# A change to a kernel

A Trainium2 kernel in raw Bass. Each change is traced through the code before it is run; then its result is given, and at the end why.

## The inputs

From the reference program:

~~~python
D_MODEL = 1024
BATCH = 1
SEQ = 512
DEPTH = 2
CHUNK = 64
HEAD_DIM = 64
ATTN_WIDTH = D_MODEL // 2
N_Q_HEADS = ATTN_WIDTH // HEAD_DIM
N_KV_HEADS = 2
GQA_GROUP = N_Q_HEADS // N_KV_HEADS
WINDOW = 128
WINDOW_CHUNKS = WINDOW // CHUNK
POOL_WIDTH = D_MODEL - ATTN_WIDTH
POOL_WINDOWS = (2, 4, 8, 16)
N_POOL_GROUPS = len(POOL_WINDOWS)
POOL_GROUP_WIDTH = POOL_WIDTH // N_POOL_GROUPS
NUM_BUCKETS = 32
MAX_DISTANCE = 128
D_FF = (8 * D_MODEL + 3 * 256 - 1) // (3 * 256) * 256
IN_WIDTH = N_Q_HEADS * HEAD_DIM + 2 * N_KV_HEADS * HEAD_DIM + POOL_WIDTH
EPS = 1e-6
NEG = -1e30
kernel_name = "hybrid_swa_sink_pool_trunk"
_drawn_inputs = setup_inputs
def setup_inputs(seed: int = 0) -> dict:
    key = jax.random.key(seed)
    ks = jax.random.split(key, 14)
    f = jnp.float32
    nrm = lambda k, shape, s: jax.random.normal(k, shape, f) * s
    return {
        "x": nrm(ks[0], (BATCH, SEQ, D_MODEL), 1.0),
        "w_in": nrm(ks[1], (DEPTH, D_MODEL, IN_WIDTH), D_MODEL ** -0.5),
        "w_o": nrm(ks[2], (DEPTH, D_MODEL, D_MODEL), D_MODEL ** -0.5),
        "attn_sink": nrm(ks[3], (DEPTH, N_Q_HEADS), 0.5),
        "rel_bias": nrm(ks[4], (NUM_BUCKETS, N_Q_HEADS), 0.5),
        "pool_w": nrm(ks[5], (DEPTH, N_POOL_GROUPS, POOL_GROUP_WIDTH, POOL_GROUP_WIDTH), POOL_GROUP_WIDTH ** -0.5),
        "pool_scale": 1.0 + nrm(ks[6], (DEPTH, POOL_WIDTH), 0.05),
        "norm_mix": 1.0 + nrm(ks[7], (DEPTH, D_MODEL), 0.05),
        "norm_ffn": 1.0 + nrm(ks[8], (DEPTH, D_MODEL), 0.05),
        "w_gate": nrm(ks[9], (DEPTH, D_MODEL, D_FF), D_MODEL ** -0.5),
        "w_up": nrm(ks[10], (DEPTH, D_MODEL, D_FF), D_MODEL ** -0.5),
        "w_down": nrm(ks[11], (DEPTH, D_FF, D_MODEL), D_FF ** -0.5),
        "norm_final": 1.0 + nrm(ks[12], (D_MODEL,), 0.05),
    }
def setup_inputs(seed=0):
    import zlib
    import numpy as np
    out = dict(_drawn_inputs(seed))
    spreads = {}
    factors = {'attn_sink': 8.0}
    for name, (base, spread) in spreads.items():
        noise = np.random.default_rng([zlib.crc32(name.encode()), seed]).standard_normal(out[name].shape)
        drawn = base * np.exp(spread * noise) if base else spread * noise
        out[name] = __import__('jax').numpy.asarray(drawn.astype(out[name].dtype))
    for name, factor in factors.items():
        out[name] = (out[name] * factor).astype(out[name].dtype)
    return out
~~~

## The kernel

This version passes the check below. Parts that the changes do not touch are left out, as marked.

~~~python
from contextlib import ExitStack
import numpy as np
import concourse.bass as bass
from concourse import mybir
F32 = mybir.dt.float32
F32R = mybir.dt.float32r
ALU = mybir.AluOpType
ACT = mybir.ActivationFunctionType
AX_X = mybir.AxisListType.X
P = 128
S = 512
D = 1024
L = 2
KT = D // P
CH = 64
NC = S // CH
HD = 64
NQ = 8
WIN = 128
NB = 32
POOL_W = (2, 4, 8, 16)
NG = len(POOL_W)
PAD = 16
FF = 2816
FT = FF // P
FH = FT // 2
IN_W = 1280
EPS = 1e-6
NEG = -1e30
REL = CH + WIN - 1
NT = NQ // 2
# ... lines 32 to 34 left out
FREE = 2
def bucket_table():
    rel = np.arange(REL) - (WIN - 1)
    half, exact = NB // 2, NB // 4
# ... lines 39 to 42 left out
    return (np.arange(NB)[:, None] == b[None, :]).astype(np.float32)
def pool_counts():
    t = np.arange(1, PAD + 1, dtype=np.float32)
    return (np.float32(1) / np.minimum(t[None, :], np.array(POOL_W, np.float32)[:, None])).astype(np.float32)
def build(nc, x, w_in, w_o, attn_sink, rel_bias, pool_w, pool_scale, norm_mix, norm_ffn,
          w_gate, w_up, w_down, norm_final, onehot, inv_counts, identity, out):
    ctx = ExitStack()
    with ctx:
        def sb(name, shape, dt=F32):
            return ctx.enter_context(nc.sbuf_tensor(name, shape, dt))
        def sem(name):
            return ctx.enter_context(nc.semaphore(name))
        ctx.enter_context(nc.allow_non_contiguous_dma(reason="small parameters, once"))
        xT = sb("xT", [P, KT, S])
        x_hi = sb("x_hi", [P, KT, S], F32R)
        x_lo = sb("x_lo", [P, KT, S], F32R)
        a_hi = sb("a_hi", [P, FH, S], F32R)
        a_lo = sb("a_lo", [P, FH, S], F32R)
        raw = sb("raw", [P, 2, FH * P])
        w_hi = sb("w_hi", [P, 2, FH * P], F32R)
        w_lo = sb("w_lo", [P, 2, FH * P], F32R)
        square = sb("square", [P, 2, S])
        square_sum = sb("square_sum", [P, S])
# ... lines 66 to 72 stand in the diff
        x_tok = work[:, 0:S // P * D].rearrange("p (t d) -> p t d", d=D)
        gate, sig, silu, act = (work[:, i * S:(i + 1) * S] for i in range(4))
        qT = work[:, 0:NT * S].rearrange("p (c t q) -> p c t q", t=NT, q=CH)
        score = work[:, NT * S:(NT + 2) * S].rearrange("p (c j k) -> p c j k", j=NT, k=WIN)
        prob = work[:, (NT + 2) * S:(NT + 2 + N_PROB) * S].rearrange("p (c j k) -> p c j k", j=NT, k=WIN)
        kT = sb("kT", [P, CH + S])
        vT = sb("vT", [P, CH + S])
        v_band = sb("v_band", [P, NC, P])
        bias = sb("bias", [P, NT, WIN])
        bias_first = sb("bias_first", [P, NT, WIN])
        probT = sb("probT", [P, 2, S])
        neg_max = sb("neg_max", [P, NC, NT])
        row_max = sb("row_max", [P, NC, NT])
        sink_arg = sb("sink_arg", [P, NC, NT])
        sink_exp = sb("sink_exp", [P, NC, NT])
        row_sum = sb("row_sum", [P, NC, NT])
        denom = sb("denom", [P, NC, NT])
        inv_denom = sb("inv_denom", [P, NC, NT])
        pool_in = sb("pool_in", [P, PAD + S])
        win_a = sb("win_a", [P, PAD + S])
# ... lines 93 to 96 left out
        ident = sb("ident", [P, P])
        eps = sb("eps", [P, 1])
        onehot_sb = sb("onehot_sb", [NB, REL])
        rel_sb = sb("rel_sb", [NB, NQ])
        rel_cols = sb("rel_cols", [NB, NQ, CH])
        bias_rows = sb("bias_rows", [P, NT, REL])
        inv_cnt = sb("inv_cnt", [P, NG, PAD])
        N_MIX = L * KT
        N_GAINS = (2 * L + 1) * KT
        N_COLS = N_GAINS + L * NG
        mix_rows = sb("mix_rows", [N_MIX, P])
        param_rows = sb("param_rows", [N_COLS - N_MIX, P])
        param_cols = sb("param_cols", [P, N_COLS])
        gains = param_cols[:, 0:N_GAINS]
        scales = param_cols[:, N_GAINS:N_COLS]
        pool_w_sb = sb("pool_w_sb", [P, L, NG, P])
        sinks = sb("sinks", [P, L, NQ])
        sink_rows = sb("sink_rows", [P, L, NT])
        neg_sink = sb("neg_sink", [P, L, NT])
        pool_wl = sb("pool_wl", [P, NG, P])
        bias_dram = nc.dram_tensor("bias_scratch", (P * NT * REL,), F32)
        def bank(name):
            return ctx.enter_context(nc.psum_tensor(name, [P, S], F32))
        acc = [bank("acc0"), bank("acc1")]
        ps_norm = bank("ps_norm")
        ps_pair = ctx.enter_context(nc.psum_tensor("ps_pair", [P, 2, S], F32))
        ps_score = [ps_pair[:, 0, :], ps_pair[:, 1, :]]
# ... lines 124 to 129 stand in the diff
        ident_loaded = sem("ident_loaded")
        mix_rows_loaded = sem("mix_rows_loaded")
        rows_loaded = sem("rows_loaded")
        bias_params_loaded = sem("bias_params_loaded")
# ... lines 134 to 139 stand in the diff
        bias_rows_psum = sem("bias_rows_psum")
        bias_rows_ready = sem("bias_rows_ready")
        bias_stored = sem("bias_stored")
        bias_loaded = sem("bias_loaded")
        x_turned = sem("x_turned")
        waits_passed = sem("waits_passed")
        loaded = [sem("loaded0"), sem("loaded1")]
        hi_split = sem("hi_split")
        lo_split = sem("lo_split")
        unit_done = sem("unit_done")
        acc_read = sem("acc_read")
        x_updated = sem("x_updated")
        x_hi_ready = sem("x_hi_ready")
        x_split = sem("x_split")
        squared = sem("squared")
        square_added = sem("square_added")
        sum_ready = sem("sum_ready")
        rms_ready = sem("rms_ready")
        rstd_ready = sem("rstd_ready")
# ... lines 159 to 198 left out
        assert sum(IN_DMAS[1::2]) == slot_before_o
        N_PARAMS = 3
        GROUPS = tuple(reversed(range(NG)))
        POOL_U = U_IN - NG
# ... lines 203 to 205 left out
        DIFF_STEP = (4, 6, 7, 8)
# ... lines 207 to 211 left out
        def ds1(i):
            return i if isinstance(i, int) else bass.ds(i, 1)
        def column(t, i):
            return t[:, i:i + 1] if isinstance(i, int) else t[:, bass.ds(i, 1)]
        early_acc = [ps_probT, ps_o]
        def apart(e):
            e.sem_inc(waits_passed, 1)
        def load_x(e, i):
            cols = slice(i * D // 4, (i + 1) * D // 4)
            e.dma_start(x_tok[:, :, cols], x[0].rearrange("(t p) d -> p t d", p=P)[:, :, cols]).then_inc(x_loaded[i], 16)
# ... lines 222 to 226 left out
        def _(sp):
            def load(n, slot, tiles, pairs):
                sp.wait_ge(hi_split, n + 1)
                sp.wait_ge(lo_split, n + 1)
                apart(sp)
                for dst, src in pairs:
                    sp.dma_start(dst, src).then_inc(loaded[slot], 16)
# ... lines 234 to 237 left out
            with sp.Fori(0, L) as l:
                w_l = w_in[bass.ds(l, 1)].rearrange("o (k p) n -> p (o k) n", p=P)
# ... lines 240 to 251 left out
                w_l = w_o[bass.ds(l, 1)]
                with sp.Fori(0, U_O // 2) as i:
                    for s in range(2):
                        v = slot_view(s, KT)
                        cols = bass.ds(i * (2 * P) + s * P, P)
# ... lines 257 to 259 left out
                        pairs += [(v[:, NT:KT, :], w_l[:, NT * P:D, cols].rearrange("o (t p) n -> p (o t) n", p=P))]
                        load(l * UL + i * 2 + (O0 + s), s, KT, pairs)
                for half in range(2):
                    with sp.Fori(0, FH) as f:
                        for s, w in enumerate((w_gate, w_up)):
                            src = w[bass.ds(l, 1), :, bass.ds(f * P + half * FH * P, P)]
                            load(l * UL + f * 2 + (F0[half] + s), s, KT,
                                 [(slot_view(s, KT), src.rearrange("o (k p) n -> p (o k) n", p=P))])
                    with sp.Fori(0, U_DN // 2) as i:
                        for s in range(2):
                            src = w_down[bass.ds(l, 1), half * FH * P:(half + 1) * FH * P,
                                         bass.ds(i * (2 * P) + s * P, P)]
                            load(l * UL + i * 2 + (D0[half] + s), s, FH,
                                 [(slot_view(s, FH), src.rearrange("o (k p) n -> p (o k) n", p=P))])
            for h in range(2):
                for tt in range(S // P):
                    sp.wait_ge(y_tok[tt % 2], h * S // P // 2 + tt // 2 + 1)
                    sp.dma_start(out[0, tt * P:(tt + 1) * P, h * S:(h + 1) * S],
                                 x_tok[:, tt, h * S:(h + 1) * S]).then_inc(out_stored, 16)
# ... lines 279 to 284 stand in the diff
                load_x(a, i)
            for at, src in ((0, norm_ffn.rearrange("l (k p) -> (l k) p", p=P)),
                            (N_MIX, norm_final.rearrange("(k p) -> k p", p=P)),
                            (N_GAINS - N_MIX, pool_scale.rearrange("l (g e) -> (l g) e", e=P))):
# ... lines 289 to 299 stand in the diff
                a.activation(w_hi[:, slot, 0:tiles * P], raw[:, slot, 0:tiles * P], ACT.Copy).then_inc(hi_split, 1)
            def x_post(event, tile, gain_row):
                a.activation(x_hi[:, ds1(tile), :], xT[:, ds1(tile), :], ACT.Copy,
                             scale=column(gains, gain_row * KT + tile)).then_inc(x_hi_ready, 1)
            def x_square(event, tile, slot):
                n = event * KT + tile
                a.wait_ge(square_added, n + 1)
                apart(a)
                a.activation(square[:, slot, :], xT[:, ds1(tile), :], ACT.Square).then_inc(squared, 1)
            def root(event):
                a.wait_ge(sum_ready, event + 1)
                a.activation(rms[:, :], ps_norm[:, :], ACT.Sqrt, scale=1.0 / D, bias=eps[:, 0:1]).then_inc(rms_ready, 1)
            a.wait_ge(const_set, 1)
            a.wait_ge(cols_ready, 1)
            def first_hi(k):
                a.wait_ge(x_updated, k + 1)
# ... lines 316 to 327 stand in the diff
            a.dma_start(bias_dram.ap().rearrange("(p n) -> p n", p=P),
                        bias_rows[:, :, :].rearrange("p j n -> p (j n)")).then_inc(bias_stored, 16)
# ... lines 330 to 341 stand in the diff
                def next_in(u):
                    split_hi(n0 + u, u % 2, KT, lc + sum(IN_DMAS[u % 2:u + 1:2]))
# ... lines 344 to 349 stand in the diff
                    n = l * NC + c
                    a.wait_ge(neg_max_ready, n + 1)
                    if c >= N_PROB:
                        a.wait_ge(probs_turned, n + 1 - N_PROB)
                    for j in range(NT):
                        a.activation(prob[:, c % N_PROB, j, :], score[:, c % 2, j, :], ACT.Exp,
                                     bias=neg_max[:, c, j:j + 1], accum_out=row_sum[:, c, j:j + 1])
                    a.wait_ge(sink_arg_ready, n + 1)
                    a.activation(sink_exp[:, c, :], sink_arg[:, c, :], ACT.Exp).then_inc(probs_ready, 1)
                def probs_out(c):
                    n = l * NC + c
                    a.wait_ge(probs_turned, n + 1)
                    if c >= 2:
                        a.wait_ge(heads_done, n - 1)
                    a.activation(probT[:, c % 2, :], ps_probT[:, :], ACT.Copy).then_inc(probT_ready, 1)
                def heads_out(c):
                    n = l * NC + c
                    a.wait_ge(heads_done, n + 1)
                    a.activation(a_hi[:, 0:NT, c * CH:(c + 1) * CH],
                                 ps_o[:, 0:NT * CH].rearrange("p (t q) -> p t q", t=NT), ACT.Copy).then_inc(heads_hi, 1)
                def pool_out(i):
                    a.wait_ge(pool_mapped, l * NG + i + 1)
                    apart(a)
                    a.activation(a_hi[:, NT + GROUPS[i], :], ps_pool[:, :], ACT.Copy,
                                 scale=column(scales, l * NG + GROUPS[i])).then_inc(pool_hi, 1)
# ... lines 375 to 389 left out
                def o_pair(i, last):
                    for s in range(2):
                        if last:
# ... lines 393 to 395 left out
                        a.wait_ge(acc_read, n0 + i * 2 + (O0 + s + 1 + FREE))
# ... lines 397 to 404 left out
                def glu_pair(half, f, split_next, last=False):
                    before = slot_before_ffn + half * U_FFN // 2
                    at = n0 + f * 2 + (F0[half] + 2)
                    def split(s):
                        split_hi(at + s, s, FH if last else KT, lc + f + (before + 2))
                    if split_next:
                        split(0)
                    a.wait_ge(acc_read, at + (FREE - 1))
                    a.activation(sig, gate, ACT.Sigmoid).then_inc(sig_ready, 1)
                    if split_next and not last:
                        split(1)
                    a.wait_ge(acc_read, at + FREE)
                    a.activation(a_hi[:, ds1(f), :], act, ACT.Copy).then_inc(act_hi, 1)
                    if split_next and last:
                        split(1)
                def down_pair(half, i, last):
                    before = slot_before_ffn + half * U_FFN // 2 + FH
                    for s in range(2):
                        if not last:
# ... lines 424 to 428 left out
                        if half == 1:
                            a.wait_ge(acc_read, n0 + i * 2 + (D0[half] + s + 1 + FREE))
                            x_post(l * 2 + 2, i * 2 + s, l + 1)
                            x_square(l * 2 + 2, i * 2 + s, s)
                def down(half):
                    with a.Fori(0, U_DN // 2 - 1) as i:
                        down_pair(half, i, False)
                    down_pair(half, U_DN // 2 - 1, True)
                for half in range(2):
                    if half == 0:
                        glu_pair(0, 0, False)
                    with a.Fori(1 - half, FH - 1) as f:
                        glu_pair(half, f, True)
                    glu_pair(half, FH - 1, True, last=True)
                    if half == 0:
                        down(0)
                with a.If(l < L - 1):
                    down(1)
            n0 = (L - 1) * UL
            for u in range(U_DN):
# ... lines 449 to 455 stand in the diff
            a.activation(rms_tok[:, :], ps_norm[:, 0:S // P], ACT.Sqrt, scale=1.0 / D, bias=eps[:, 0:1]).then_inc(token_rms, 1)
            a.wait_ge(token_rstd, 1)
            for h in range(2):
                for tt in range(1, S // P, 2):
                    a.wait_ge(y_turned, h * S // P + tt + 1)
                    a.activation(x_tok[:, tt, h * S:(h + 1) * S], y_banks[h][tt], ACT.Copy,
                                 scale=rstd_tok[:, tt:tt + 1]).then_inc(y_tok[1], 1)
# ... lines 463 to 478 stand in the diff
                                w_hi[:, slot, 0:tiles * P].bitcast(F32), ALU.subtract).then_inc(lo_split, 1)
            def add_square(event, tile, slot):
                n = event * KT + tile
                p.wait_ge(squared, n + 1)
                p.wait_ge(square_added, n + FREE)
                p.tensor_tensor(square_sum[:, :], square_sum[:, :], square[:, slot, :], ALU.add).then_inc(square_added, 1)
            def add_first_squares(event):
                if not isinstance(event, int) or event:
                    p.wait_ge(sum_ready, event)
# ... lines 488 to 495 stand in the diff
            for k in range(2, KT):
                add_square(0, k, k % 2)
            with p.Fori(0, L) as l:
                n0 = l * UL
                for u in range(2, POOL_U + 2):
                    split_lo(n0 + u, u % 2, KT)
                ws = l * WINDOW_STEPS
                def window(i, e):
                    if e == 1:
                        p.wait_ge(pairs_summed, l * NG + i + 1)
                    else:
                        p.wait_ge(window_step, ws + sum(GROUPS[:i]) + e - 1)
                    src, dst = (win_a, win_b)[(e - 1) % 2], (win_a, win_b)[e % 2]
                    p.tensor_tensor(dst[:, PAD:PAD + S], src[:, PAD:PAD + S], src[:, PAD - (1 << e):PAD + S - (1 << e)],
                                    ALU.add).then_inc(window_step, 1)
                def scale_probs(c):
                    n = l * NC + c
                    p.wait_ge(inv_denom_ready, n + 1)
                    p.tensor_tensor(prob[:, c % N_PROB, :, :], prob[:, c % N_PROB, :, :],
                                    inv_denom[:, c, :].unsqueeze(2).to_broadcast([P, NT, WIN]), ALU.mult).then_inc(probs_scaled, 1)
# ... lines 516 to 522 left out
                split_lo(n0 + POOL_U + 2 + NG - 1, 1, KT)
# ... lines 524 to 535 left out
                def glu_pair(half, f, last):
                    for s in range(2):
                        split_lo(n0 + f * 2 + (F0[half] + 2 + s), s, FH if last else KT)
                def down_pair(half, i, last):
                    for s in range(2):
                        split_lo(n0 + i * 2 + (D0[half] + 2 + s), s, KT if last else FH)
                        if half == 1:
                            if last:
# ... lines 544 to 548 left out
                    with p.Fori(1, U_DN // 2 - 1) as i:
                        down_pair(half, i, False)
                    down_pair(half, U_DN // 2 - 1, True)
                for half in range(2):
                    with p.Fori(0, FH - 1) as f:
                        glu_pair(half, f, False)
                    glu_pair(half, FH - 1, True)
                    if half == 0:
                        down(0)
                with p.If(l < L - 1):
                    down(1)
            for u in range(U_DN - 1):
                if u + FREE < U_DN:
                    split_lo((L - 1) * UL + D0[1] + 2 + u, u % 2, FH)
                if u == 1:
                    add_first_squares(2 * L)
                elif u > 1:
                    add_square(2 * L, u, u % 2)
        @block.tensor
        def _(pe):
# ... lines 569 to 592 stand in the diff
            def unit(n, slot, tiles, hi, lo, ready=None, order=None, part=None, bank=None, read_to=None):
                order = order or list(range(tiles))
                lo_k, hi_k = part or (0, tiles)
                bank = acc[slot] if bank is None else bank
                if lo_k == 0:
                    unit_waits(n, read_to)
                for at in range(lo_k, hi_k):
                    k = order[at]
                    if ready:
                        ready(k)
                    cols = slice(k * P, (k + 1) * P)
                    terms = ((w_hi, hi), (w_hi, lo), (w_lo, hi))
                    for m, (w, r) in enumerate(terms):
                        mm = pe.matmul(bank[:, :], w[:, slot, cols], r[:, k, :],
                                       start=(at == 0 and m == 0), stop=(at == tiles - 1 and m == 2))
                if hi_k == tiles:
                    mm.then_inc(unit_done, 1)
            def first_pairs(n, event, sum_in):
                x_ready = lambda k: pe.wait_ge(x_split, event * KT + k + 1)
                for i in range(4):
                    for part in ((0, KT // 2), (KT // 2, KT)):
                        unit(n + i, i % 2, KT, x_hi, x_lo, part=part, ready=None if i else x_ready,
                             bank=early_acc[i] if i < 2 else None, read_to=n + i - 4 if i >= 2 else None)
                        if i == sum_in and part[0] == 0:
# ... lines 617 to 622 stand in the diff
                    def ready(k):
                        pe.wait_ge(act_split, l * (2 * FH) + half * FH + k + 1)
                    for s in range(2):
                        unit(l * UL + i * 2 + (D0[half] + s), s, FH, a_hi, a_lo, ready=ready if first and s == 0 else None)
                down_pair(0, True)
                with pe.Fori(1, U_DN // 2) as i:
                    down_pair(i, False)
            with pe.Fori(0, L) as l:
# ... lines 631 to 637 stand in the diff
                mm.then_inc(v_turned, 1)
                for u in range(4, POOL_U):
                    unit(n0 + u, u % 2, KT, x_hi, x_lo)
                def scores(c):
                    n = l * NC + c
                    if c == 0:
                        pe.wait_ge(acc_read, n0 + (U_IN - NG + FREE))
                        pe.wait_ge(v_band_ready, l + 1)
                    else:
                        pe.wait_ge(scores_biased, n)
                    for j in range(NT):
                        g, t = j // 2, 2 * (j % 2)
                        part = slice(g * HD, (g + 1) * HD)
                        mm = pe.matmul(ps_score[g][:, (j % 2) * WIN:(j % 2 + 1) * WIN], qT[part, c, t:t + 2, :].rearrange("d t q -> d (t q)"),
                                       kT[part, c * CH:c * CH + WIN], start=True, stop=True)
                    mm.then_inc(scores_done, 1)
                def turn_probs(c):
                    n = l * NC + c
                    pe.wait_ge(probs_scaled, n + 1)
                    if c:
                        pe.wait_ge(probT_ready, n)
                    for j in range(NT):
                        mm = pe.transpose(ps_probT[:, j * P:(j + 1) * P], prob[:, c % N_PROB, j, :], ident[:, :])
                    mm.then_inc(probs_turned, 1)
                def values(c):
# ... lines 663 to 666 left out
                    for g in range(2):
                        mm = pe.matmul(ps_o[g * HD:(g + 1) * HD, 0:2 * P], v_band[:, c, g * HD:(g + 1) * HD],
                                       probT[:, c % 2, g * 2 * P:(g + 1) * 2 * P], start=True, stop=True)
                    mm.then_inc(heads_done, 1)
                def map_pool(i):
                    n = l * NG + i
# ... lines 673 to 677 left out
                    pe.matmul(ps_pool[:, :], pool_wl[:, GROUPS[i], :], pool_d[:, :], start=True, stop=True).then_inc(pool_mapped, 1)
                def pool_ready(k):
                    if k >= NT:
                        pe.wait_ge(pool_split, l * NG + GROUPS.index(k - NT) + 1)
# ... lines 682 to 709 left out
                for s in range(2):
                    if s == 1:
                        o_part(1, (3, 4))
                    for t in range(NT):
                        for w in (w_hi, w_lo):
                            pe.matmul(acc[s][:, :], w[:, s, t * P:(t + 1) * P], a_hi[:, t, :], start=False, stop=False)
                    if s == 0:
                        pe.wait_ge(heads_split, l * NC + NC)
                    for t in range(NT):
                        mm = pe.matmul(acc[s][:, :], w_hi[:, s, t * P:(t + 1) * P], a_lo[:, t, :], start=False, stop=(t == NT - 1))
                    mm.then_inc(unit_done, 1)
# ... lines 721 to 735 left out
                with pe.If(l < L - 1):
                    down(l, 1)
            down(L - 1, 1)
            def turn_y(h, tt):
                for k in range(KT // 2):
                    mm = pe.transpose(y_banks[h][tt][:, k * P:(k + 1) * P],
                                      xT[:, h * KT // 2 + k, tt * P:(tt + 1) * P], ident[:, :])
                mm.then_inc(y_turned, 1)
            pe.wait_ge(y_ready, KT // 2)
            for tt in range(S // P):
                turn_y(0, tt)
            pe.wait_ge(square_added, 2 * L * KT + KT - 1 + FREE)
            pe.wait_ge(squared, 2 * L * KT + KT)
            for t in range(S // P):
                pe.matmul(ps_norm[:, t:t + 1], square_sum[:, t * P:(t + 1) * P], ones[:, 0:1], start=True, stop=False)
                mm = pe.matmul(ps_norm[:, t:t + 1], square[:, 1, t * P:(t + 1) * P], ones[:, 0:1], start=False, stop=True)
            mm.then_inc(token_sums, 1)
            pe.wait_ge(y_ready, KT)
            for tt in range(S // P):
                if tt == S // P - 1:
                    pe.wait_ge(y_tok[0], 1)
                turn_y(1, tt)
        @block.vector
        def _(v):
            v.sem_inc(acc_read, FREE)
            def x_lo_part(event, tile, gain_row):
                v.wait_ge(x_hi_ready, event * KT + tile + 1)
# ... lines 763 to 782 stand in the diff
            for h in range(2):
                part = slice(h * CH, (h + 1) * CH)
                v.tensor_copy(sink_rows[part, :, :], s2[part, :, :, h]).then_inc(setup_dve, 1)
            v.wait_ge(setup_dve, 2)
            v.tensor_scalar(neg_sink[:, :, :], sink_rows[:, :, :], -1.0, None, ALU.mult).then_inc(setup_dve, 1)
            def invert_rms(event):
                v.wait_ge(rms_ready, event + 1)
                v.reciprocal(rstd[:, :], rms[:, :]).then_inc(rstd_ready, 1)
                v.wait_ge(rstd_ready, event + 1)
                apart(v)
            def x_add(n, slot, tile):
                v.wait_ge(unit_done, n + 1 + FREE)
                v.tensor_tensor(xT[:, ds1(tile), :], acc[slot][:, :], xT[:, ds1(tile), :], ALU.add).then_inc(acc_read, 1)
            def times_rstd(n, bank, dst, chunks=False):
                v.wait_ge(unit_done, n + 1 + FREE)
                src, r = bank[:, :], rstd[:, :]
                if chunks:
                    src, r = (t.rearrange("p (c q) -> p c q", q=CH) for t in (src, r))
                v.tensor_tensor(dst, src, r, ALU.mult).then_inc(acc_read, 1)
            with v.Fori(0, L) as l:
                n0 = l * UL
                e0 = l * 2
                v.tensor_copy(pool_wl[:, :, :], pool_w_sb[:, bass.ds(l, 1), :, :].rearrange("p o g e -> p (o g) e")).then_inc(pool_wl_ready, 1)
                invert_rms(e0)
                times_rstd(n0, early_acc[0], kT[:, CH:CH + S])
                times_rstd(n0 + 1, early_acc[1], vT[:, CH:CH + S])
                for t in range(NT):
                    times_rstd(n0 + 2 + t, acc[t % 2], qT[:, :, t, :], chunks=True)
                    if t == 1:
                        v.wait_ge(v_turned, l + 1)
                        for h in range(2):
                            last = v.tensor_copy(v_band[:, h * NT:(h + 1) * NT, :].rearrange("p c d -> p (c d)"), ps_score[h])
                        last.then_inc(v_band_ready, 1)
                def biased(c):
# ... lines 817 to 820 left out
                    v.scalar_tensor_tensor(score[:, c % 2, :, :].rearrange("p (g t) k -> p g (t k)", g=2), ps_pair[:, :, 0:2 * WIN],
                                           HD ** -0.5, (bias_first if c == 0 else bias)[:, :, :].rearrange("p (g t) k -> p g (t k)", g=2),
# ... lines 823 to 826 left out
                    v.scalar_tensor_tensor(neg_max[:, c, :], row_max[:, c, :], -1.0,
                                           neg_sink[:, bass.ds(l, 1), :].rearrange("p o j -> p (o j)"),
                                           ALU.mult, ALU.min).then_inc(neg_max_ready, 1)
                    v.wait_ge(neg_max_ready, n + 1)
                    v.tensor_tensor(sink_arg[:, c, :], sink_rows[:, bass.ds(l, 1), :].rearrange("p o j -> p (o j)"),
# ... lines 832 to 838 left out
                def heads_lo(c):
                    v.wait_ge(heads_hi, l * NC + c + 1)
                    cols = slice(c * CH, (c + 1) * CH)
                    v.tensor_tensor(a_lo[:, 0:NT, cols], ps_o[:, 0:NT * CH].rearrange("p (t q) -> p t q", t=NT),
                                    a_hi[:, 0:NT, cols].bitcast(F32), ALU.subtract).then_inc(heads_split, 1)
                def pool_in_and_pairs(i):
                    if i:
                        v.wait_ge(pool_d_ready, l * NG + i)
                    times_rstd(n0 + POOL_U + i, acc[i % 2], pool_in[:, PAD:PAD + S])
                    v.wait_ge(acc_read, n0 + (POOL_U + i + 1 + FREE))
                    v.tensor_tensor(win_a[:, PAD:PAD + S], pool_in[:, PAD:PAD + S], pool_in[:, PAD - 1:PAD + S - 1],
                                    ALU.add).then_inc(pairs_summed, 1)
                def pool_diff(i):
                    g = GROUPS[i]
                    n = l * NG + i
                    total = (win_a, win_b)[g % 2]
                    if g:
                        v.wait_ge(window_step, l * WINDOW_STEPS + sum(GROUPS[:i + 1]))
                    else:
                        v.wait_ge(pairs_summed, n + 1)
                    if i:
                        v.wait_ge(pool_mapped, n)
                    v.scalar_tensor_tensor(pool_d[:, PAD:S], total[:, 2 * PAD:PAD + S], 1.0 / POOL_W[g],
                                           pool_in[:, 2 * PAD:PAD + S], ALU.mult, ALU.subtract)
                    v.tensor_tensor(head_mean[:, :], total[:, PAD:2 * PAD], inv_cnt[:, g, :], ALU.mult).then_inc(head_mean_ready, 1)
                    v.wait_ge(head_mean_ready, n + 1)
                    v.tensor_tensor(pool_d[:, 0:PAD], head_mean[:, :], pool_in[:, PAD:2 * PAD], ALU.subtract).then_inc(pool_d_ready, 1)
                def pool_lo(i):
                    g = GROUPS[i]
                    v.wait_ge(pool_hi, l * NG + i + 1)
                    v.scalar_tensor_tensor(a_lo[:, NT + g, :], ps_pool[:, :], column(scales, l * NG + g),
                                           a_hi[:, NT + g, :].bitcast(F32), ALU.mult, ALU.subtract).then_inc(pool_split, 1)
                v.wait_ge(bias_loaded, 64)
                v.wait_ge(const_set, 1)
                for c in range(STEPS):
                    if c >= 4:
                        heads_lo(c - 4)
                    if c < NC:
# ... lines 877 to 882 stand in the diff
                        if c == DIFF_STEP[i] and i < NG - 1:
# ... lines 884 to 891 stand in the diff
                        x_lo_part(e0 + 1, i * 2 + s, ffn_gain(l))
                with v.Fori(0, U_O // 2) as i:
                    o_pair(i)
                invert_rms(e0 + 1)
                def glu_pair(half, f, banks):
                    n = l * (2 * FH) + f + half * FH
                    times_rstd(n0 + f * 2 + F0[half], banks[0], gate)
                    v.wait_ge(sig_ready, n + 1)
                    v.tensor_tensor(silu, gate, sig, ALU.mult).then_inc(silu_ready, 1)
                    v.wait_ge(silu_ready, n * 2 + 1)
                    v.tensor_tensor(silu, silu, rstd[:, :], ALU.mult).then_inc(silu_ready, 1)
                    v.wait_ge(silu_ready, n * 2 + 2)
                    v.wait_ge(unit_done, n0 + f * 2 + (F0[half] + 2 + FREE))
                    v.tensor_tensor(act, banks[1][:, :], silu, ALU.mult).then_inc(acc_read, 1)
                    v.wait_ge(act_hi, n + 1)
                    v.tensor_tensor(a_lo[:, ds1(f), :], act, a_hi[:, ds1(f), :].bitcast(F32),
                                    ALU.subtract).then_inc(act_split, 1)
                def down(half):
                    with v.Fori(0, U_DN // 2) as i:
# ... lines 911 to 914 left out
                for half in range(2):
                    if half == 0:
                        glu_pair(0, 0, early_acc)
                    with v.Fori(1 - half, FH) as f:
                        glu_pair(half, f, acc)
                    if half == 0:
                        down(0)
                with v.If(l < L - 1):
                    down(1)
            for u in range(U_DN):
# ... lines 925 to 927 left out
                v.tensor_scalar(xT[:, u, :], xT[:, u, :], column(gains, 2 * L * KT + u), None, ALU.mult).then_inc(y_ready, 1)
# ... lines 929 to 931 left out
            for h in range(2):
                for tt in range(0, S // P, 2):
                    v.wait_ge(y_turned, h * S // P + tt + 1)
                    v.tensor_scalar(x_tok[:, tt, h * S:(h + 1) * S], y_banks[h][tt], rstd_tok[:, tt:tt + 1], None,
                                    ALU.mult).then_inc(y_tok[0], 1)
_INS = ["x", "w_in", "w_o", "attn_sink", "rel_bias", "pool_w", "pool_scale", "norm_mix", "norm_ffn",
        "w_gate", "w_up", "w_down", "norm_final"]
def kernel(**inputs):
# ... lines 940 to 943 left out
    data |= {"onehot": bucket_table(), "inv_counts": pool_counts(), "identity": np.eye(P, dtype=np.float32)}
# ... lines 945 to 950 left out
~~~

## The check

Each version is built for the chip and then run in the instruction-level simulator with its race detector on. The run must end, and the outputs must be finite and agree with the reference within bounds. A version can fail by a data race, a semaphore race, a deadlock, NaN or inf, wrong values, a read of memory that it has not written, or a refusal by the build. The simulator fills memory that was never written with NaN and refuses most reads of bytes that still belong to an earlier tile.

## Change 1, to the kernel above

~~~diff
--- before.py
+++ after.py
@@ -66,7 +66,7 @@
         rms = sb("rms", [P, S])
         rstd = sb("rstd", [P, S])
         rms_tok = sb("rms_tok", [P, S // P])
-        root_warm = sb("root_warm", [P, 1])
+        table_warm = sb("table_warm", [P, 2])
         rstd_tok = sb("rstd_tok", [P, S // P])
         N_PROB = 3
         work = sb("work", [P, (NT + 2 + N_PROB) * S])
@@ -124,6 +124,11 @@
         ps_probT = bank("ps_probT")
         ps_o = bank("ps_o")
         ps_pool = bank("ps_pool")
+        x_banks = [acc[0][:, :], acc[1][:, :], ps_score[0], ps_score[1]]
+        bias_banks = [ps_norm, ps_pool]
+        BIAS_COLS = 224
+        params_psum = ps_pool[:, 2 * BIAS_COLS:2 * BIAS_COLS + N_COLS]
+        assert REL <= BIAS_COLS
         y_banks = [[ps_score[0], ps_score[1], ps_probT[:, :], ps_o[:, :]],
                    [ps_pool[:, :], acc[0][:, :], acc[1][:, :], ps_score[0]]]
         x_loaded = [sem(f"x_loaded{i}") for i in range(4)]
@@ -134,6 +139,7 @@
         params_loaded = sem("params_loaded")
         cols_turned = sem("cols_turned")
         cols_ready = sem("cols_ready")
+        eps_set = sem("eps_set")
         const_set = sem("const_set")
         setup_dve = sem("setup_dve")
         bias_cols_ready = sem("bias_cols_ready")
@@ -279,6 +285,7 @@
             sp.wait_ge(out_stored, 16 * 2 * (S // P))
         @block.scalar
         def _(a):
+            a.sem_inc(hi_split, FREE)
             a.dma_start(mix_rows[:, :], norm_mix.rearrange("l (k p) -> (l k) p", p=P)).then_inc(mix_rows_loaded, 16)
             a.dma_start(ident[:, :], identity).then_inc(ident_loaded, 16)
             for i in range(2, 4):
@@ -289,11 +296,8 @@
                 a.dma_start(param_rows[at:at + src.shape[0], :], src).then_inc(rows_loaded, 16)
             a.dma_start(onehot_sb[:, :], onehot).then_inc(bias_params_loaded, 16)
             a.dma_start(rel_sb[:, :], rel_bias).then_inc(bias_params_loaded, 16)
-            for dst, src in ((inv_cnt[:, :, :], inv_counts.partition_broadcast(P)),
-                             (sinks[:, :, :], attn_sink.partition_broadcast(P)),
-                             (pool_w_sb[:, :, :, :], pool_w.rearrange("l g c e -> c l g e"))):
-                a.dma_start(dst, src).then_inc(params_loaded, 16)
-            a.sem_inc(hi_split, FREE)
+            a.wait_ge(eps_set, 1)
+            a.activation(table_warm[:, 0:1], eps[:, :], ACT.Copy)
             def split_hi(n, slot, tiles, load_count):
                 a.wait_ge(loaded[slot], load_count * 16)
                 a.wait_ge(unit_done, n + 1)
@@ -316,12 +320,19 @@
                 x_post(0, k, 0)
             for k in range(KT):
                 first_hi(k)
-                if k == 1:
+                if k == 2:
                     split_hi(0, 0, KT, 1)
                 if 2 <= k < 6:
                     x_square(0, k - 2, k % 2)
                 if k == 3:
+                    a.wait_ge(bias_params_loaded, 32)
+                    a.activation(rel_cols[:, :, :], rel_sb[:, :].unsqueeze(2).to_broadcast([NB, NQ, CH]),
+                                 ACT.Copy).then_inc(bias_cols_ready, 1)
                     split_hi(1, 1, KT, 1)
+                    for dst, src in ((inv_cnt[:, :, :], inv_counts.partition_broadcast(P)),
+                                     (sinks[:, :, :], attn_sink.partition_broadcast(P)),
+                                     (pool_w_sb[:, :, :, :], pool_w.rearrange("l g c e -> c l g e"))):
+                        a.dma_start(dst, src).then_inc(params_loaded, 16)
             x_square(0, 4, 0)
             x_square(0, 5, 1)
             a.wait_ge(bias_rows_ready, 1)
@@ -330,12 +341,6 @@
             x_square(0, 6, 0)
             x_square(0, 7, 1)
             a.wait_ge(cols_ready, 2)
-            a.wait_ge(bias_stored, 16)
-            row = NT * REL
-            for dst, key in ((bias, 0), (bias_first, CH)):
-                for h in range(2):
-                    shifted = bass.AP(bias_dram, h * CH * row + CH - 1 + key, [[row - 1, CH], [REL, NT], [1, WIN - key]])
-                    a.dma_start(dst[h * CH:(h + 1) * CH, :, key:WIN], shifted).then_inc(bias_loaded, 16)
             with a.Fori(0, L) as l:
                 n0 = l * UL
                 lc = l * slot_layer
@@ -344,6 +349,13 @@
                 next_in(2)
                 next_in(3)
                 root(l * 2)
+                with a.If(l < 1):
+                    a.wait_ge(bias_stored, 16)
+                    row = NT * REL
+                    for dst, key in ((bias, 0), (bias_first, CH)):
+                        for h in range(2):
+                            shifted = bass.AP(bias_dram, h * CH * row + CH - 1 + key, [[row - 1, CH], [REL, NT], [1, WIN - key]])
+                            a.dma_start(dst[h * CH:(h + 1) * CH, :, key:WIN], shifted).then_inc(bias_loaded, 16)
                 for u in range(4, POOL_U + 2):
                     next_in(u)
                 def exps(c):
@@ -449,7 +461,7 @@
                 if u + FREE < U_DN:
                     split_hi(n0 + D0[1] + 2 + u, u % 2, FH, L * slot_layer - U_DN // 2 + u // 2 + 2)
                 elif u == U_DN - 1:
-                    a.activation(root_warm[:, :], eps[:, :], ACT.Sqrt)
+                    a.activation(table_warm[:, 1:2], eps[:, :], ACT.Sqrt)
                 a.wait_ge(acc_read, n0 + D0[1] + u + 1 + FREE)
                 x_square(2 * L, u, u % 2)
             a.wait_ge(token_sums, 1)
@@ -463,16 +475,16 @@
         @block.gpsimd
         def _(g_):
             p = g_
+            p.sem_inc(lo_split, FREE)
+            p.sem_inc(square_added, FREE)
+            p.memset(eps[:, :], EPS).then_inc(eps_set, 1)
             p.memset(ones[:, :], 1.0)
-            p.memset(eps[:, :], EPS)
             p.memset(kT[:, 0:CH], 0.0)
             p.memset(vT[:, 0:CH], 0.0)
             p.memset(pool_in[:, 0:PAD], 0.0)
             p.memset(win_a[:, 0:PAD], 0.0)
             p.memset(win_b[:, 0:PAD], 0.0)
             p.memset(bias_first[:, :, 0:CH], NEG).then_inc(const_set, 1)
-            p.sem_inc(lo_split, FREE)
-            p.sem_inc(square_added, FREE)
             def split_lo(n, slot, tiles):
                 p.wait_ge(hi_split, n + 1 + FREE)
                 p.tensor_tensor(w_lo[:, slot, 0:tiles * P], raw[:, slot, 0:tiles * P],
@@ -488,8 +500,6 @@
                     apart(p)
                 p.wait_ge(squared, event * KT + 2)
                 p.tensor_tensor(square_sum[:, :], square[:, 0, :], square[:, 1, :], ALU.add).then_inc(square_added, 2)
-            p.wait_ge(bias_params_loaded, 32)
-            p.tensor_copy(rel_cols[:, :, :], rel_sb[:, :].unsqueeze(2).to_broadcast([NB, NQ, CH])).then_inc(bias_cols_ready, 1)
             split_lo(0, 0, KT)
             add_first_squares(0)
             split_lo(1, 1, KT)
@@ -569,24 +579,23 @@
             pe.sem_inc(unit_done, FREE)
             pe.wait_ge(ident_loaded, 16)
             pe.wait_ge(mix_rows_loaded, 16)
-            pe.transpose(ps_pool[:, 0:N_MIX], mix_rows[:, :], ident[0:N_MIX, 0:N_MIX]).then_inc(cols_turned, 1)
+            pe.transpose(params_psum[:, 0:N_MIX], mix_rows[:, :], ident[0:N_MIX, 0:N_MIX]).then_inc(cols_turned, 1)
             for k in range(KT):
                 if k % 2 == 0:
                     pe.wait_ge(x_loaded[k // 2], 16)
-                if k >= 2:
-                    pe.wait_ge(x_updated, k - 1)
+                if k >= 4:
+                    pe.wait_ge(x_updated, k - 3)
                 for tt in range(S // P):
-                    mm = pe.transpose(acc[k % 2][:, tt * P:(tt + 1) * P], x_tok[:, tt, k * P:(k + 1) * P], ident[:, :])
+                    mm = pe.transpose(x_banks[k % 4][:, tt * P:(tt + 1) * P], x_tok[:, tt, k * P:(k + 1) * P], ident[:, :])
                 mm.then_inc(x_turned, 1)
-                if k == 5:
-                    pe.wait_ge(bias_cols_ready, 1)
-                    for j in range(NT):
-                        mm = pe.matmul(ps_score[j // 2][:, (j % 2) * 256:(j % 2) * 256 + REL],
-                                       rel_cols[:, 2 * j:2 * j + 2, :].rearrange("b h q -> b (h q)"), onehot_sb[:, :],
-                                       start=True, stop=True)
-                    mm.then_inc(bias_rows_psum, 1)
+            pe.wait_ge(bias_cols_ready, 1)
+            for j in range(NT):
+                mm = pe.matmul(bias_banks[j // 2][:, (j % 2) * BIAS_COLS:(j % 2) * BIAS_COLS + REL],
+                               rel_cols[:, 2 * j:2 * j + 2, :].rearrange("b h q -> b (h q)"), onehot_sb[:, :],
+                               start=True, stop=True)
+            mm.then_inc(bias_rows_psum, 1)
             pe.wait_ge(rows_loaded, 16 * 3)
-            pe.transpose(ps_pool[:, N_MIX:N_COLS], param_rows[:, :], ident[0:N_COLS - N_MIX, 0:N_COLS - N_MIX]).then_inc(cols_turned, 1)
+            pe.transpose(params_psum[:, N_MIX:N_COLS], param_rows[:, :], ident[0:N_COLS - N_MIX, 0:N_COLS - N_MIX]).then_inc(cols_turned, 1)
             def unit_waits(n, read_to=None):
                 pe.wait_ge(lo_split, n + 1 + FREE)
                 pe.wait_ge(acc_read, n + 1 if read_to is None else read_to + 1 + FREE)
@@ -617,6 +626,7 @@
                             sum_squares(event)
             def sum_squares(event):
                 pe.wait_ge(square_added, event * KT + KT + FREE)
+                pe.wait_ge(bias_rows_ready, 1)
                 pe.matmul(ps_norm[:, :], ones[:, :], square_sum[:, :], start=True, stop=True).then_inc(sum_ready, 1)
             def down(l, half):
                 def down_pair(i, first):
@@ -631,7 +641,6 @@
                 n0 = l * UL
                 e0 = l * 2
                 first_pairs(n0, e0, 2)
-                pe.wait_ge(bias_rows_ready, 1)
                 pe.wait_ge(acc_read, n0 + (2 + FREE))
                 for c in range(NC):
                     mm = pe.transpose(ps_score[c // 4][:, (c % 4) * P:(c % 4 + 1) * P], vT[:, c * CH:c * CH + WIN], ident[:, :])
@@ -763,20 +772,20 @@
                 v.scalar_tensor_tensor(x_lo[:, ds1(tile), :], xT[:, ds1(tile), :], column(gains, gain_row * KT + tile),
                                        x_hi[:, ds1(tile), :].bitcast(F32), ALU.mult, ALU.subtract).then_inc(x_split, 1)
             v.wait_ge(cols_turned, 1)
-            v.tensor_copy(param_cols[:, 0:N_MIX], ps_pool[:, 0:N_MIX]).then_inc(cols_ready, 1)
+            v.tensor_copy(param_cols[:, 0:N_MIX], params_psum[:, 0:N_MIX]).then_inc(cols_ready, 1)
             v.wait_ge(cols_ready, 1)
             for k in range(KT + 1):
                 if k < KT:
                     v.wait_ge(x_turned, k + 1)
-                    v.tensor_copy(xT[:, k, :], acc[k % 2][:, :]).then_inc(x_updated, 1)
+                    v.tensor_copy(xT[:, k, :], x_banks[k % 4]).then_inc(x_updated, 1)
                 if k:
                     x_lo_part(0, k - 1, 0)
             v.wait_ge(bias_rows_psum, 1)
             for j in range(NT):
-                last = v.tensor_copy(bias_rows[:, j, :], ps_score[j // 2][:, (j % 2) * 256:(j % 2) * 256 + REL])
+                last = v.tensor_copy(bias_rows[:, j, :], bias_banks[j // 2][:, (j % 2) * BIAS_COLS:(j % 2) * BIAS_COLS + REL])
             last.then_inc(bias_rows_ready, 1)
             v.wait_ge(cols_turned, 2)
-            v.tensor_copy(param_cols[:, N_MIX:N_COLS], ps_pool[:, N_MIX:N_COLS]).then_inc(cols_ready, 1)
+            v.tensor_copy(param_cols[:, N_MIX:N_COLS], params_psum[:, N_MIX:N_COLS]).then_inc(cols_ready, 1)
             v.wait_ge(cols_ready, 2)
             v.wait_ge(params_loaded, 16 * N_PARAMS)
             s2 = sinks[:, :, :].rearrange("p l (j h) -> p l j h", h=2)
@@ -877,6 +886,8 @@
                         biased(c)
                     if 1 <= c <= NC:
                         normaliser(c - 1)
+                    if c == DIFF_STEP[NG - 1]:
+                        pool_diff(NG - 1)
                     if c in MAP_STEP:
                         pool_lo(MAP_STEP.index(c))
                     for i in range(NG):
@@ -884,8 +895,6 @@
                             pool_diff(i)
                         if c == PAIRS_STEP[i]:
                             pool_in_and_pairs(i)
-                    if c == DIFF_STEP[NG - 1]:
-                        pool_diff(NG - 1)
                 def o_pair(i):
                     for s in range(2):
                         x_add(n0 + i * 2 + (O0 + s), s, i * 2 + s)
~~~

### Trace

1. Hunks in order.
 - `root_warm` becomes `table_warm` [P,2].
 - `x_banks` (acc0, acc1, both halves of ps_pair), `bias_banks` (ps_norm, ps_pool), `params_psum` (a slice of ps_pool) and semaphore `eps_set` are added.
 - ACT: `hi_split` is pre-incremented first, the parameter DMAs move to k == 3, and a Copy of eps is added.
 - ACT: `rel_cols` is now made here, and `split_hi(0)` moves to k == 2.
 - ACT: the bias reload moves under `a.If(l < 1)`.
 - Pool: the pre-increments and the eps memset go first, and the rel_cols copy is removed.
 - PE: x transposes use four banks, the bias matmuls move after them into ps_norm and ps_pool, and parameter transposes go to `params_psum`.
 - PE: the `bias_rows_ready` wait moves into `sum_squares`.
 - DVE: reads follow the new banks, and `pool_diff(NG - 1)` moves ahead of `pool_lo`.

2. Sizes. N_COLS = 40 + 8 = 48, so `params_psum` is columns 448..495. REL = 191, so the bias blocks are columns 0..190 and 224..414. All fit in 512 fp32 columns and are disjoint. SBUF grows by 4 bytes per partition.

3. Warm-up. `p.memset(eps...).then_inc(eps_set, 1)` precedes `a.wait_ge(eps_set, 1)`, and then eps is read. Column 0 of `table_warm` is written here and column 1 at the end; neither is read. A Copy from SBUF to SBUF is legal on ACT. This closes.

4. Are x bank reuses ordered? k = 0..3 take banks 0..3 with no wait. k = 4 waits `x_updated` >= 1, which is the copy out of bank 0; k = 7 waits >= 4, the copy out of bank 3. The DVE copies k in order from `x_banks[k % 4]`. The first later writer of acc[0] is unit n0+2, after unit n0 waited `x_split` >= 8. The DVE reaches x_split 8 only after copying tile 7, so acc and ps_score are both free. The v transposes into ps_score also come after `first_pairs`. Closed.

5. Startup counts on ACT and Pool. `hi_split` starts at 2 and `split_hi(0)` at k == 2 makes it 3, which `split_lo(0)` awaits. `x_square` for n = 0 and 1 needs `square_added` 1 and 2, met by FREE = 2. At k = 4, n = 2 needs 3; `add_first_squares` raises it to 4 after squared >= 2 (k = 2 and 3) and split_lo(0), both available. `split_lo(1)` needs hi_split 4, reached at k = 3. SP's first two loads need hi_split and lo_split >= 1 and 2, met at the start. No cycle.

6. rel_cols. ACT waits `bias_params_loaded` 32, both DMAs, then writes and increments `bias_cols_ready`. PE waits for that, so both rel_cols and onehot_sb are covered. The x transposes that ACT needs by k = 3 come before PE's wait. Closed. The three parameter DMAs still give 48 for the DVE's `params_loaded` wait.

7. Bias reload. In layer 0, ACT waits for `bias_stored`, then issues four DMAs, 64 in total. The DVE's `v.wait_ge(bias_loaded, 64)` guards the reads of bias. Layer 1 issues none and the count stays 64. Does `root(0)` ahead of it form a loop? `sum_ready` needs `bias_rows_ready` from the DVE setup, which needs bias_rows_psum and earlier tile work. ACT has already passed bias_rows_ready before the store. No loop. The bias_first memset was covered by ACT's const_set wait, and its columns are disjoint.

8. ps_norm. The DVE reads bias rows for j = 0 and 1 there. The first sum matmul overwrites the bank, but `sum_squares` now waits `bias_rows_ready` >= 1. Closed.

9. ps_pool, first use. PE writes columns 448..463 and increments cols_turned, and the DVE copies them before its first x_updated increment. PE's bias matmuls follow x waits up to x_updated >= 4, so that read is finished. Start flags clear accumulation bits only, not data.

10. ps_pool, second use. After `mm.then_inc(bias_rows_psum, 1)`, PE has only `pe.wait_ge(rows_loaded, 16 * 3)` and then `pe.transpose(params_psum[:, N_MIX:N_COLS], ...)`. The DVE after `v.wait_ge(bias_rows_psum, 1)` reads `bias_banks[j // 2]`, for j = 2 and 3 ps_pool columns 0..190 and 224..414, on all 128 partitions. PE's output is columns 464..495 of that bank, also on 128 partitions. Does a semaphore order the two? rows_loaded comes from ACT's DMAs and says nothing of the DVE. `bias_rows_ready` is awaited by PE only later, in `sum_squares`. The DVE's `cols_turned` >= 2 wait comes after its four bias reads. Nothing orders them.

11. Do disjoint columns save it? The Trainium skill's PSUM page says that a TensorE write and a VectorE read in one bank and quadrant collide even at different addresses, and that the guard must be by bank and quadrant. If rows_loaded arrives late enough, the transpose lands during the j = 2 or 3 read. In the old version bias rows sat in ps_score while the parameters sat in ps_pool, so the two streams used different banks.

12. `pool_diff(3)` at c = 8. It waits `pairs_summed` 4 and `pool_mapped` 3. Whether `pool_in_and_pairs(3)` or a needed `pool_lo` was due in the same step depends on PAIRS_STEP and MAP_STEP, whose lines are left out. A deadlock there can be neither shown nor excluded.

13. Weighing. x banks, ps_norm reuse, startup counts and bias reload close. The printed fault is the unordered pair in bank ps_pool: the parameter transpose against the DVE's bias row reads, during setup and so ahead of the pool schedule. Its bytes are disjoint, so a byte-only detector could let it through, but an ordering check by bank should report it. The forecast is a data race of the bank conflict kind.

Verdict before the run: it fails with a data race (chance of passing: 36 in 100).

### Result

The version failed with a data race.

~~~text
PsumBankConflict: PSUM bank conflict (core 0): DVE READ(ps_pool) and the earlier PE WRITE(ps_pool) both use PSUM bank 7, partitions 0-31, and nothing orders them: the earlier instruction is PE instruction #38 and engine DVE is only synchronized with PE instructions through #37.
Prior Instruction I-1682 :  PE Matmult wait:S[rows_loaded]>=48 out=[dt.float32@ps_pool_set+464:[[512, 128], [1, 32]]] in=[dt.float32@ident_set:[[128, 32], [1, 32]], dt.float32@param_rows_set:[[128, 32], [1, 128]]] start_tensor_calc=True stop_tensor_calc=True is_transpose=True tile_size=(32, 128) tile_position=(0, 0)  update:S[cols_turned]++1
Current Instruction I-3267 : DVE TensorCopy out=[dt.float32@bias_rows_set+382:[[764, 128], [1, 191]]] in=[dt.float32@ps_pool_set:[[512, 128], [1, 191]]] 
~~~

## Trying a fix

Step 10 found this: PE #38, the `rows_loaded` transpose at `ps_pool` column 464, against the DVE read from column 0, the `j == 2` bias copy, in bank 7. PE must wait for `bias_rows_ready`, which the last bias copy increments, before that transpose.

~~~diff
--- before.py
+++ after.py
@@ -596,4 +596,5 @@
             mm.then_inc(bias_rows_psum, 1)
             pe.wait_ge(rows_loaded, 16 * 3)
+            pe.wait_ge(bias_rows_ready, 1)
             pe.transpose(params_psum[:, N_MIX:N_COLS], param_rows[:, :], ident[0:N_COLS - N_MIX, 0:N_COLS - N_MIX]).then_inc(cols_turned, 1)
             def unit_waits(n, read_to=None):
~~~

The transpose now follows all four bias copies. Those copies need only `bias_rows_psum` and earlier tile work; the DVE asks for `cols_turned` 2 afterwards, so the new wait closes no cycle. No count changes. The remaining risk is the early `pool_diff(NG - 1)`: left-out steps could put its `pairs_summed` or `pool_mapped` producer later in step 8, a deadlock that the first fault hid. That risk is moderate. Chance of passing: 77 in 100.

The patched version passed the check.

The run confirms the cause and the added wait; the patched version was not run on a chip. The patch cures the fault: the transpose follows the four DVE bias copies. PE takes its waits in program order, so in layer 0 the new wait also holds units 0 and 1 behind those copies; without it they could issue ahead of the wait in `sum_squares`. The doubt in the forecast about `pool_diff(NG - 1)` rested on left-out lines, and no deadlock showed. The `bias_rows_ready` wait in `sum_squares` is now redundant for order, but harmless. No hunk was tested alone.

## Why change 1 failed

PSUM accesses by two engines are guarded by bank and quadrant, not by address; the Trainium skill's PSUM page gives the rule. Before the change the bias rows stood in `ps_score` and the parameters in `ps_pool`, so separate banks protected the pair without a wait. By that page an overlap on the chip raises `PSUM_COLLISION` and can spoil the read. How often these two would meet on a chip was not measured.

The trace in hindsight. The forecast was right. Step 10 decided it, by finding that no semaphore orders the transpose against the DVE's reads before it issues. Step 11 then supplied the bank rule.

Step 12 rested on left-out lines, the values of `PAIRS_STEP` and `MAP_STEP`. The patched version keeps the moved `pool_diff(NG - 1)` and passes, so that doubt closes for the simulator. Step 13 left open whether the detector compares bytes or banks; the message shows that the checker compares bank and partitions.

To carry over. When a change moves a result into a PSUM bank that another result already uses, list the accesses to that bank by different engines, and for each pair in one quadrant find the wait that orders the two; disjoint columns do not replace it.
